# A change to a kernel

A Trainium2 kernel in raw Bass. Each change is traced through the code before it is run; then its result is given, and at the end why.

## The inputs

From the reference program:

~~~python
D_MODEL = 1024
BATCH = 1
SEQ = 256
DEPTH = 2
GDN_HEADS = 4
GDN_DK = 128
GDN_DV = 128
GDN_CHUNK = 64
CONV_K = 4
MLA_HEADS = 8
MLA_Q_LORA = 384
MLA_KV_LORA = 256
MLA_NOPE = 128
MLA_ROPE = 64
MLA_DV = 128
ROPE_THETA = 10000.0
Q_BLOCK = 128
LRU_WIDTH = 512
LRU_BLOCKS = 8
LRU_BW = LRU_WIDTH // LRU_BLOCKS
RG_C = 8.0
RMS_EPS = 1e-6
L2_EPS = 1e-6
GDN_WIDTH = GDN_HEADS * GDN_DV
MLA_WIDTH = MLA_HEADS * MLA_DV
MIX_WIDTH = GDN_WIDTH + MLA_WIDTH + LRU_WIDTH
MLA_QK = MLA_NOPE + MLA_ROPE
IN_SPLITS = (GDN_HEADS * GDN_DK, GDN_HEADS * GDN_DK, GDN_WIDTH, GDN_HEADS, GDN_HEADS, GDN_WIDTH,
             MLA_Q_LORA, MLA_KV_LORA, MLA_ROPE, MLA_WIDTH,
             LRU_WIDTH, LRU_WIDTH)
IN_WIDTH = sum(IN_SPLITS)
CHUNK = 64
N_MEM = 256
N_A_LAYERS = DEPTH // 2
N_B_LAYERS = DEPTH - N_A_LAYERS
MAIN_WIDTH = 3 * D_MODEL // 4
MEM_WIDTH = D_MODEL // 4
MIX_WIDTH_2 = MAIN_WIDTH + MEM_WIDTH
HG_HEAD_DIM = 128
HG_HEADS = MAIN_WIDTH // HG_HEAD_DIM
FOX_HEAD_DIM = 64
def setup_inputs(seed=0):
    out = dict(first_inputs(seed))
    for name, value in second_inputs(seed + 1).items():
        if name != "x":
            out[name + "_2"] = value
    return out
def setup_inputs(seed=0):
    import zlib
    import numpy as np
    out = dict(_drawn_inputs(seed))
    spreads = {}
    factors = {'norm_gain': 5.493,
     'gdn_out_norm': 8.0,
     'mla_q_norm': 8.0,
     'mla_kv_norm': 8.0,
     'lru_conv_b': 2.764,
     'lru_b_r': 8.0,
     'lru_b_i': 8.0,
     'final_norm': 4.451,
     'ffn1_norm_2': 4.717,
     'mix_norm_2': 3.845,
     'mem_norm_2': 8.0,
     'mem_q_gain_2': 8.0,
     'mem_k_gain_2': 8.0,
     'hgrn_o_gain_2': 5.598,
     'fox_q_gain_2': 22.896,
     'kv_norm_2': 8.0,
     'fox_f_bias_2': 5.795,
     'fox_k_gain_2': 8.0,
     'ffn2_norm_2': 5.61}
    for name, (base, spread) in spreads.items():
        noise = np.random.default_rng([zlib.crc32(name.encode()), seed]).standard_normal(out[name].shape)
        drawn = base * np.exp(spread * noise) if base else spread * noise
        out[name] = __import__('jax').numpy.asarray(drawn.astype(out[name].dtype))
    for name, factor in factors.items():
        out[name] = (out[name] * factor).astype(out[name].dtype)
    return out
~~~

## The kernel

This version passes the check below. Parts that the changes do not touch are left out, as marked.

~~~python
from contextlib import ExitStack
import numpy as np
import concourse.bass as bass
from concourse import mybir
F32 = mybir.dt.float32
F32R = mybir.dt.float32r
U32 = mybir.dt.uint32
ALU = mybir.AluOpType
ACT = mybir.ActivationFunctionType
AX = mybir.AxisListType.X
P = 128
S = 256
# ... lines 13 to 27 left out
OFF = dict(gq=0, gk=512, gv=1024, ab=1536, gz=1544, mq=2056, mkv=2440, mkr=2696, mz=2760, lx=3784, lz=4296)
CONST = {}
def constant_array():
# ... lines 31 to 51 left out
    put("ones", np.ones((P, P)))
    put("ones64", (i[:, None] // 64) == (i[None, :] // 64))
    rot = np.zeros((P, P))
    for b in (0, 64):
        for m in range(32):
            rot[b + m + 32, b + m] = -1.0
            rot[b + m, b + m + 32] = 1.0
    put("rot", rot)
    inv = (np.float32(1.0) / (np.float32(10000.0) ** (np.arange(0, ROPE, 2, dtype=np.float32) / np.float32(ROPE)))).astype(np.float32)
    ang = (np.arange(S, dtype=np.float32)[:, None] * inv[None, :]).astype(np.float32)
    ang = np.concatenate([ang, ang], 1).T
    put("cos", np.concatenate([np.cos(ang)] * 2, 0))
    put("sin", np.concatenate([np.sin(ang)] * 2, 0))
    put("minus_row", np.concatenate([-np.eye(12), np.zeros((20, 12)), -np.eye(12)], 0))
    return np.concatenate(cols, 1)
VEC = {}
def vector_array(p):
    cols = []
    def put(name, a):
        VEC[name] = (sum(c.shape[1] for c in cols), a.shape[1])
        cols.append(np.ascontiguousarray(a, np.float32))
    def feat(v):
        return v.reshape(-1, P).T
    def rows(v):
        return np.broadcast_to(v[None, :], (P, v.shape[0]))
    def twice(v):
        return np.concatenate([v, v])[:, None]
    for l in range(2):
        put(f"norm_gain{l}", feat(p["norm_gain"][l]))
        put(f"gdn_conv{l}", p["gdn_conv_w"][l].reshape(4, 12, P).transpose(2, 1, 0).reshape(P, 48))
        put(f"dt_bias{l}", rows(p["gdn_dt_bias"][l]))
        put(f"a_log{l}", rows(p["gdn_a_log"][l]))
        put(f"gdn_out_norm{l}", feat(p["gdn_out_norm"][l]))
        put(f"mla_norm{l}", np.concatenate([feat(p["mla_q_norm"][l]), feat(p["mla_kv_norm"][l])], 1))
        put(f"lru_conv{l}", p["lru_conv_w"][l].reshape(4, 4, P).transpose(2, 1, 0).reshape(P, 16))
        put(f"lru_conv_b{l}", feat(p["lru_conv_b"][l]))
        put(f"b_r{l}", feat(p["lru_b_r"][l]))
        put(f"b_i{l}", feat(p["lru_b_i"][l]))
        put(f"a_param{l}", feat(p["lru_a_param"][l]))
        for n in ("ffn1_norm", "mix_norm", "mem_norm", "ffn2_norm"):
            put(f"{n}{l}", feat(p[n + "_2"][l]))
        put(f"mem_q_gain{l}", twice(p["mem_q_gain_2"][l]))
        put(f"mem_k_gain{l}", twice(p["mem_k_gain_2"][l]))
    put("hgrn_lb", feat(p["hgrn_lb_logits_2"][0]))
    put("hgrn_o_gain", feat(p["hgrn_o_gain_2"][0]))
    put("fox_q_gain", twice(p["fox_q_gain_2"][0]))
    put("fox_k_gain", twice(p["fox_k_gain_2"]))
    put("kv_norm", feat(p["kv_norm_2"]))
    put("fox_f_bias", rows(p["fox_f_bias_2"]))
    return np.concatenate(cols, 1)
def lru_array(p):
    out = np.zeros((2, P, 2, 4, P), np.float32)
    for g, name in enumerate(("lru_w_r", "lru_w_i")):
        w = p[name].reshape(2, 4, 2, 64, 64)
        for half in range(2):
            a = slice(64 * half, 64 * half + 64)
            out[:, a, g, :, a] = w[:, :, half].transpose(0, 2, 1, 3)
    return out.reshape(2, P, 1024)
PAIRS = DFF // 256
LABEL = dict(pt="pv", gdn_u="gdn_o", gdn_w="gdn_o", gdn_n="gdn_o", sc="att")
def ffn_of(st):
    return st[:2]
def schedule():
    out = []
    for l in range(2):
        out.append(("norm", f"n{l}", "x", f"norm_gain{l}"))
        out.append(("ab", l))
        def proj(name, j=0):
            return ("proj", l, name, j)
# ... lines 121 to 127 stand in the diff
                  8: ([("ukv", l, 0, 0)], [("ukv", l, 0, 1)]), 16: ([("ukv", l, 1, 0)], [("ukv", l, 1, 1), rots[0]]),
                  32: ([rots[1]], [proj("mz", 0)]), 64: ([rots[2]], [("sc", f"m{l}", 0)])}
        out += [("tri", l, 0, 1), ("trid", l, 0, 1), proj("gz", 1), ("tri", l, 1, 1), ("trid", l, 1, 1)]
        m = f"m{l}"
        for s in LEVELS[1:]:
            for n in range(2):
                out += [("tri", l, n, s)] + beside[s][n] + [("trid", l, n, s)]
        out += [("gdn_u", l, 0), ("att", m, 0), ("sm", m, 0), proj("mz", 1), ("gdn_o", l, 0), rots[3], rots[4], ("gdn_u", l, 1), ("pt", m, 0)]
        out += [("sc", m, 1), ("gdn_w", l), ("att", m, 1), ("gdn_n", l, 0), ("sm", m, 1), proj("mz", 2), ("pv", m, 0), ("gdn_o", l, 1)]
        out += [("pt", m, 1), ("att", m, 2), ("gdn_n", l, 1), ("pv", m, 1), ("sm", m, 2), ("parts", f"h{l}", "c", "a"), ("parts", f"h{l}", ("b", 0))]
        out += [proj("mz", 3), ("pt", m, 2), ("att", m, 3), ("pv", m, 2), ("sm", m, 3), ("gate", l, 3), ("parts", f"h{l}", ("b", 1))]
        o = ("outp", f"h{l}", 16)
        out += [(*o, 0, 2), ("parts", f"h{l}", ("b", 2)), (*o, 2, 3), ("pt", m, 3), (*o, 3, 4), ("pv", m, 3), ("parts", f"h{l}", ("b", 3)), (*o, 4, 16)]
    out.append(("final",))
    for l in range(2):
        mem_norm = (f"mm{l}", "mem", f"mem_norm{l}")
        first = ("norm", f"f1{l}", "x", f"ffn1_norm{l}")
        out += [first if l == 0 else ("norm_in", *first[1:]), ("ffn", f"f1{l}", 0, 5), ("norm_front", *mem_norm)]
        for i in range(KD // 2):
            out += [("ffn", f"f1{l}", 5 + i, 6 + i), ("norm_part", *mem_norm, i)]
        out += [("ffn", f"f1{l}", 9, PAIRS), ("memkv", l)]
        out += [("norm", f"mix{l}", "x", f"mix_norm{l}")]
        if l == 0:
            out += [("pa", "f", 0), ("memke", 0), ("pa", "f", 1), ("pa", "f", 2), ("pa", "q", 0), ("hg_f",), ("memkn", 0), ("pa", "q", 1)]
            out += [("pa", "q", 2), ("hg_q",), ("pa", "i", 0), ("hg_d",), ("hg_level", 1), ("pa", "i", 1), ("hg_level", 2), ("pa", "qm", 0)]
            out += [("hg_level", 4), ("memq", 0), ("hg_level", 8), ("pa", "i", 2), ("att", "e0", 0), ("hg_level", 16), ("att", "e0", 1), ("sm", "e0", 0)]
            out += [("pa", "g", 0), ("pt", "e0", 0), ("hg_level", 32), ("pv", "e0", 0), ("sm", "e0", 1), ("hg_level", 64), ("pa", "g", 1)]
            out += [("hg_g",), ("hg_kdT",), ("pt", "e0", 1), ("pa", "g", 2), ("hg_state",), ("pv", "e0", 1), ("parts", "s0", "m"), ("hg_o", 0)]
            out += [("hg_n", 0), ("parts", "s0", ("o", 0, 0), ("o", 0, 1)), ("outp", "s0", 8, 0, 2), ("hg_o", 1), ("outp", "s0", 8, 2, 3)]
            out += [("hg_n", 1), ("outp", "s0", 8, 3, 5), ("parts", "s0", ("o", 1, 0), ("o", 1, 1)), ("outp", "s0", 8, 5, 8)]
        else:
            out += [("memke", 1), ("pb", "qm", 0), ("pb", "q", 0), ("memkn", 1), ("memq", 1), ("pb", "q", 1), ("att", "e1", 0), ("sm", "e1", 0)]
            out += [("pb", "q", 2), ("fox_q", 0), ("pt", "e1", 0), ("att", "e1", 1), ("fox_q", 1), ("fox_q", 2), ("pv", "e1", 0), ("sm", "e1", 1)]
            out += [("att", "x", 0), ("pb", "g", 0), ("pt", "e1", 1), ("sm", "x", 0), ("pb", "g", 1), ("pt", "x", 0), ("att", "x", 1), ("pv", "e1", 1)]
            out += [("pv", "x", 0), ("sm", "x", 1), ("pb", "g", 2), ("parts", "s1", "m"), ("pt", "x", 1), ("att", "x", 2), ("pv", "x", 1)]
            out += [("sm", "x", 2), ("outp", "s1", 8, 0, 1), ("pt", "x", 2), ("att", "x", 3), ("pv", "x", 2), ("sm", "x", 3), ("outp", "s1", 8, 1, 2)]
            out += [("pt", "x", 3), ("parts", "s1", ("x", 0), ("x", 1)), ("att", "x", 4), ("pv", "x", 3), ("sm", "x", 4), ("outp", "s1", 8, 2, 3)]
            out += [("pt", "x", 4), ("parts", "s1", ("x", 2), ("x", 3)), ("att", "x", 5), ("sm", "x", 5), ("outp", "s1", 8, 3, 4), ("pv", "x", 4)]
            out += [("pt", "x", 5), ("pv", "x", 5), ("outp", "s1", 8, 4, 5), ("parts", "s1", ("x", 4), ("x", 5)), ("outp", "s1", 8, 5, 8)]
        out += [("norm", f"f2{l}", "x", f"ffn2_norm{l}"), ("ffn", f"f2{l}", 0, PAIRS)]
        if l == 0:
            out += [("norm", "kv", "x", "kv_norm"), ("pk", "v", 0), ("pk", "k", 0), ("pk", "f", 0), ("pk", "k", 1), ("pkt",), ("fox_s",), ("pk", "k", 2), ("fox_d",)]
            out += [("pk", "v", 1), ("fox_e",), ("fox_k", 0, 1, 2)]
            out += [("norm_turn", "f11", "x", "ffn1_norm1"), ("pk", "v", 2)]
    return out
def outp_steps(id):
    if id[0] == "h":
        pairs = [(b, t) for b in (6, 7, 0, 1, 2) for t in range(NT)]
        return pairs + [(b, t) for t in range(NT) for b in (3, 4, 5)]
    if id == "s0":
        return [(3, 0), (3, 1), (0, 0), (1, 0), (2, 0), (0, 1), (1, 1), (2, 1)]
    return [(3, 0), (3, 1), (0, 0), (1, 0), (0, 1), (2, 0), (1, 1), (2, 1)]
def outp_parts(id, b, t):
    if id[0] == "h":
        return ["a"] if b < 2 else ["c"] if b > 5 else [("b", b - 2)]
    if b == 3:
        return ["m"]
    return [("o", t, b // 2)] if id == "s0" else [("x", 2 * b), ("x", 2 * b + 1)]
def weight_blocks(w):
    out = []
    def cols(key, a, c0, c1):
        out.append((key, [(a.rearrange("(k p) n -> p k n", p=P)[:, :, c0:c1], 0, c1 - c0)], (a.shape[0] // P, c1 - c0)))
    def heads(key, a, c0):
        src = a.rearrange("(k p) n -> p k n", p=P)[:, :, c0:c0 + 384].rearrange("p k (h c) -> p k h c", h=2)
        pieces = [(src[:, :, h, 0:NOPE], NOPE * h, NOPE * h + NOPE) for h in range(2)]
        pieces += [(src[:, :, h, NOPE:192], 256 + ROPE * h, 256 + ROPE * h + ROPE) for h in range(2)]
        out.append((key, pieces, (a.shape[0] // P, 384)))
    for st in schedule():
# ... lines 196 to 199 left out
        elif kind == "proj":
# ... lines 201 to 247 left out
        self.at = {}
# ... lines 249 to 256 left out
    def wait_ge(self, name, value):
        if self.waited.get(name, 0) < value:
            self.eng.wait_ge(self.sems(name), value)
            self.waited[name] = value
    def mark(self, *keys, frees=None, used=None):
        n = self.count[self.sem] = self.count.get(self.sem, 0) + 1
        for key in keys + ((("used", used),) if used is not None else ()):
            assert key not in self.new.at or self.new.at[key][0] == self.sem, key
            self.new.at[key] = (self.sem, n)
        if frees is not None:
            self.new.freed.setdefault(frees, []).append((self.sem, n))
        return self.sems(self.sem), 1
    def last(self):
        return self.sem, self.count[self.sem]
def two_blocks(nc, w, out, old):
# ... lines 272 to 299 left out
        last = {split_no[(base, b)]: n for n, (b, _) in enumerate(steps)}
# ... lines 301 to 305 left out
    with ctx:
        sem_of = {}
        def sems(name):
            if name not in sem_of:
                sem_of[name] = ctx.enter_context(nc.semaphore(name))
            return sem_of[name]
        def at(key):
            return old.at[key] if old.at else ("counting", 1)
        def sb(name, shape, dtype=F32):
            return ctx.enter_context(nc.sbuf_tensor(name, shape, dtype))
        ncon = w["const"].shape[1]
        nvec = w["vec"].shape[1]
        const = sb("const", [P, ncon])
        vec = sb("vec", [P, nvec])
        x = sb("x", [P, NT, D])
        over_raw = ExitStack()
        ring = over_raw.enter_context(nc.sbuf_tensor("ring", [P, RING, SLOT], F32))
        over_raw.close()
        rest = sb("weights_rest", [P, RING, SLOT], F32R)
        small = sb("small", [P, 384])
        sb("half_line", [P, 16])
        xT = sb("xT", [P, KD, 2, S], F32R)
        sb("rest_of_lines", [P, 48])
        ARENA = 28464 + 80
        xh, xl = xT[:, :, 0], xT[:, :, 1]
        wh = sb("weights_high", [P, HIGHS, SLOT], F32R)
        over_raw = ExitStack()
        arena = over_raw.enter_context(nc.sbuf_tensor("arena", [P, ARENA], F32))
        over_raw.close()
        first_half = ExitStack()
        arena_parts = first_half.enter_context(nc.sbuf_tensor("arena_parts", [P, ARENA], F32R))
        PB = [ctx.enter_context(nc.psum_tensor(f"bank{i}", [P, 512], F32)) for i in range(8)]
        def C(name, rows=P):
            a, b = CONST[name]
            return const[0:rows, a:b]
        def V(name):
            a, n = VEC[name]
            return vec[:, a:a + n]
        ident = C("ident")
        ones = C("ones")
        def pick(h, at):
            return ident[at:at + 4, at + h:at + h + 1].to_broadcast([4, P])
        top = [0]
        def view(*dims, at=None, parts=False):
            n = int(np.prod(dims))
            if at is None:
                at = top[0]
                top[0] += n
                assert top[0] <= ARENA, top[0]
            v = (arena_parts if parts else arena)[:, at:at + n]
            names = "abcd"[:len(dims)]
            if len(dims) > 1:
                v = v.rearrange(f"p ({' '.join(names)}) -> p {' '.join(names)}", **dict(zip(names[1:], dims[1:])))
            return v
        cin0 = top[0]
        cin = view(16, 3 + S)
        qn = view(8, S, at=cin0)
        vv = view(NT, D, at=cin0 + 8 * S)
        cq0 = top[0]
        cq = view(16, S)
        kn = view(8, S, at=cq0)
        qr_q = view(4, S, at=cq0 + 8 * S)
        ptbuf = view(2, 2, 2, P, at=cq0 + 8 * S)
        top[0] += 16
        mixed_l = view(16, S, at=top[0], parts=True)
        mixed = view(16, S)
        top[0] += 48
        mqkv_l = view(5, S, at=top[0], parts=True)
        mqkv = view(5, S)
        mqkv_h = view(5, S, at=top[0], parts=True)
        qp = view(5, S)
# ... lines 377 to 386 stand in the diff
        xs = view(NT, D, at=tt0)
        pbuf = view(2, 2, 2, S, at=tt0)
        final_gain = view(D, at=top[0])
        U = view(2, 4, P)
        final_sq = view(D, at=top[0])
        AM = view(2, 4, P)
        l_r, l_i, l_t, l_s = (view(4, S, at=tt0 + 4 * S * i) for i in range(4))
        St = view(4, P, at=top[0])
        eg = view(4, P)
        kdec = view(4, P)
# ... lines 397 to 402 stand in the diff
        first_half.close()
        over_raw = ExitStack()
        ring_more = over_raw.enter_context(nc.sbuf_tensor("ring_more", [P, 1, SLOT], F32))
        over_raw.close()
        rest_more = sb("weights_rest_more", [P, 1, SLOT], F32R)
        hh, hl = (sb(n, [P, 2, 2, S], F32R) for n in ("hidden_high", "hidden_rest"))
        ARENA = 24208 + 128
        over_raw = ExitStack()
        arena = over_raw.enter_context(nc.sbuf_tensor("arena2", [P, ARENA], F32))
        over_raw.close()
        arena_parts = sb("arena2_parts", [P, ARENA], F32R)
        top[0] = 0
        xs2 = view(NT, D)
        pb2 = view(2, 2, 2, S, at=0)
        pt2 = view(2, 2, 2, P)
        up = view(2, S, at=top[0])
        sq2 = view(2, 2, S)
        rn2 = view(2, 2, S)
        sg = view(2, 2, S)
        km = view(2, S)
        qm = view(2, S)
        vm = view(NT, 256)
        top[0] += 16
        mix2_l = view(8, S, at=top[0], parts=True)
        memT_l = mix2_l
        mix2 = view(8, S)
        top[0] += 48
        qf = view(6, S)
        fT = arena[0:12, top[0]:top[0] + S]
        spans = view(6 * S)
        hk = view(6, S)
        kf = view(6, S, at=top[0])
        vf = view(NT, 768, at=top[0] + 6 * S)
        hE = view(6, S)
        hX = view(6, S)
        mem = view(NT, D, at=top[0])
        ST = view(12, P)
        hv = view(NT, 768)
        memT_h = view(KD, S, at=top[0] + 16, parts=True)
        kdT = view(6, P)
        SC = view(12, 64, at=top[0])
        hS = view(6, P)
        top[0] += KD * S - 12 * P + 64
        D_parts = view(P + S, at=top[0], parts=True)
        top[0] += P + S
        minus_row = view(12, at=top[0], parts=True)
        top[0] += 12
        ident_parts = view(P, at=top[0], parts=True)
        top[0] += P
        diag_parts = view(P, at=top[0], parts=True)
        top[0] += P
        assert top[0] <= ARENA
        col = [0]
        def scol(*dims):
            n = int(np.prod(dims))
            v = small[:, col[0]:col[0] + n]
            col[0] += n
            if len(dims) > 1:
                names = "abcd"[:len(dims)]
                v = v.rearrange(f"p ({' '.join(names)}) -> p {' '.join(names)}", **dict(zip(names[1:], dims[1:])))
            return v
        ss = scol(2)
        rstd = scol(2)
        ssg = scol(2)
        floor = scol(2)
        rstd_final = scol(2)
        beta = scol(2, 4)
        gg = scol(2, 4)
        gcol = scol(2, 4)
# ... lines 472 to 518 left out
        before = dict(zip(norms, [None] + norms))
# ... lines 520 to 543 left out
        GATES = {"gz": 0, "mz": 4, "lz": 12}
# ... lines 545 to 615 left out
        def _(eng):
# ... lines 617 to 647 left out
            def mm(o, a, b, first=True, last=True):
                return eng.matmul(o, a, b, start=first, stop=last)
# ... lines 650 to 711 left out
                if fresh[0] != id:
                    fresh[:] = [id, 0]
            def need_slice(n):
                if fresh[0] and fresh[1] == n:
                    pe.wait_ge(*at(("xl", fresh[0], SLICES[n])))
                    fresh[1] += 1
            def ab_of_tokens(t):
                key = ("ab", 1)
                b, wv, m = PB[new.bank[key]], landed(key), ROPE + 8
                for n, k in enumerate(SLICES):
                    pe.wait_ge(*at(("xl", "n1", t, k)))
                    if k >= 4:
                        second_half(key)
                    for i, (a, z) in enumerate(products(wv, [xh, xl])):
                        ins = mm(b[0:m, t * P:t * P + P], a[:, k, 0:m], z[:, k, t * P:t * P + P],
                                 n == 0 and i == 0, n == KD - 1 and i == 2)
                return ins
            def st_ab(st):
                if st[1]:
                    ab_of_tokens(1).then_inc(*pe.mark(st, used=st))
                    return
                need_xT(f"n{st[1]}")
                feature_major(st, st, landed(st), [(0, ROPE + 8)], KD, [xh, xl])
            def st_abt(st):
                l = st[1]
                pe.wait_ge(*at(("abT", l)))
                b = group(st)
                for t in range(NT):
                    ins = mm(b[:, t * 8:t * 8 + 8], rows[ROPE:ROPE + 8, 0, t * P:t * P + P], ident[ROPE:ROPE + 8, ROPE:ROPE + 8])
                ins.then_inc(*pe.mark(st))
            def st_proj(st):
                wv = landed(st)
                n = blocks[block_no[st]][2][1]
                feature_major(st, st, wv, [(c, P) for c in range(0, n, P)], KD, [xh, xl])
            def st_lru(st):
                l = st[1]
                wv = landed(st)[0]
                for i in range(4):
                    pe.wait_ge(*at(("conv", l, 12 + i)))
                    b = group(("lru", l, i))
                    for g in range(2):
                        ins = mm(b[:, g * S:g * S + S], wv[:, g, i * P:i * P + P], cq[:, 12 + i, :])
                    ins.then_inc(*pe.mark(("lru", l, i), **dict(used=st) if i == 3 else {}))
            def st_decay(st):
                l = st[1]
                eng.wait_ge(sems("const_in"), 16)
                pe.wait_ge(*at(("gbeta", l)))
                tri = C("tri")
                b = group(("gcol", l))
                for t in range(2):
                    mm(b[:, t * 4:t * 4 + 4], tri[:, 0:P], gg[:, t, :])
                    ins = mm(b[0:4, 8 + t * P:8 + t * P + P], gg[:, t, :], tri[:, 0:P])
                ins.then_inc(*pe.mark(("gcol", l)))
                b = group(("brow", l))
                for t in range(2):
                    ins = mm(b[32:36, t * P:t * P + P], beta[:, t, :], ident)
                ins.then_inc(*pe.mark(("brow", l)))
            def st_decay_b(st):
                l = st[1]
                pe.wait_ge(*at(("rows", l)))
                for p in range(H_G // 2):
                    bg, bb = group(("gb", l, p)), group(("bb", l, p))
                    for f in range(2):
                        part = slice(f * S, f * S + S)
                        mm(bg[:, part], pick(2 * p + f, 0), rows[0:4, 0, :])
                        ins = mm(bb[:, part], pick(2 * p + f, 32), rows[32:36, 1, :])
                    ins.then_inc(*pe.mark(("gb", l, p)))
            def st_l2(st):
                _, l, half = st
# ... lines 781 to 787 stand in the diff
                    b = group(("vT", l, n))
                    pe.wait_ge(*at(("silu", l, 2)))
                    for h in range(4):
                        ins = eng.transpose(b[:, h * P:h * P + P], cq[:, 8 + h, n * P:n * P + P], ident)
                    ins.then_inc(*pe.mark(("vT", l, n)))
            def st_mla_norm(st):
                l = st[1]
                b = group(("mn", l))
                pe.wait_ge(*at(("msq", l, 0)))
                for i in range(3):
                    mm(b[:, 0:S], ones, l_sq(i), i == 0, i == 2)
                for i in range(2):
                    ins = mm(b[:, S:2 * S], ones, l_sq(3 + i), i == 0, i == 1)
                ins.then_inc(*pe.mark(("mn", l)))
            def st_gdn_a(st):
                _, l, n = st
                tok = slice(n * P, n * P + P)
                for p in range(4):
                    pe.wait_ge(*at(("qk", l, p)))
                b = group(("kT", l, n))
                for h in range(4):
                    ins = eng.transpose(b[:, h * P:h * P + P], cq[:, 4 + h, tok], ident)
                ins.then_inc(*pe.mark(("kT", l, n)))
                b = group(("G", l, n))
                for h in range(4):
                    ins = mm(b[:, h * P:h * P + P], cq[:, 4 + h, tok], cq[:, 4 + h, tok])
                ins.then_inc(*pe.mark(("G", l, n)))
                b = group(("Q", l, n))
                for h in range(4):
                    ins = mm(b[:, h * P:h * P + P], cq[:, 4 + h, tok], cq[:, h, tok])
                ins.then_inc(*pe.mark(("Q", l, n)))
            def st_tri(st):
                _, l, n, s = st
                if s == 1:
                    return
                pe.wait_ge(*at(("AM", l, n, s)))
                pe.wait_ge(*at(("T", l, n, s // 2)))
                b = group(("U", l, n, s))
                for h in range(4):
                    for at_rows, at_cols in quarters(s):
                        o = b[at_rows, h * P:h * P + P][:, at_cols]
                        ins = mm(o, AM[:, n, h, at_rows], TT[:, n, 0, h, at_cols])
                ins.then_inc(*pe.mark(("U", l, n, s)))
            def st_trid(st):
                _, l, n, s = st
                if s == 1:
                    pe.wait_ge(*at(("AM", l, n, s)))
                    b = group(("D", l, n, 1, 0))
                    for h in range(4):
                        ins = eng.transpose(b[:, h * P:h * P + P], AM[:, n, h, :], ident)
                    ins.then_inc(*pe.mark(("D", l, n, 1, 0)))
                    return
                pe.wait_ge(*at(("Us", l, n, s)))
                for z in range(2) if s < LEVELS[-1] else (1,):
                    b = group(("D", l, n, s, z))
                    for h in range(4):
                        for at_rows, at_cols in quarters(s, True):
                            o = b[at_rows, h * P:h * P + P][:, at_cols]
                            if z == 0:
                                ins = mm(o, TT[:, n, 1, h, at_rows], U[:, n, h, at_cols])
                            else:
                                ins = mm(o, U[:, n, h, at_rows], TT[:, n, 1, h, at_cols])
                    ins.then_inc(*pe.mark(("D", l, n, s, z)))
            def st_gdn_u(st):
                _, l, n = st
                pe.wait_ge(*at(("TTb", l, n)))
                pe.wait_ge(*at(("vtm", l, n)))
                b = group(("u", l, n))
# ... lines 856 to 892 left out
            def st_gdn_n(st):
# ... lines 894 to 896 left out
                mm(b[:, :], ones, sq[:, n, :, :].rearrange("p a b -> p (a b)")).then_inc(*pe.mark(("on", l, n)))
# ... lines 898 to 1297 left out
            def st_hg_n(st):
# ... lines 1299 to 1301 left out
                for g, (a, m) in enumerate(((0, 4), (4, 2))):
                    pe.wait_ge(*at(("hosq", n, g)))
                    b = group(("hon", n, g), among=range(4))
                    mm(b[:, 0:m * P], ones, sq2[:, g, :, :].rearrange("p a b -> p (a b)")[:, 0:m * P]).then_inc(*pe.mark(("hon", n, g)))
            def st_fox_norm(st):
                z = st[0][-1]
                for p in st[1:]:
                    pe.wait_ge(*at((f"f{z}sq", p)))
# ... lines 1310 to 1318 left out
            PEX = dict(gate=None, lru_b=None, lru_c=None, silu=None, decay_b=st_decay_b, vT=st_vT, norm=st_norm, ab=st_ab, abt=st_abt, parts=None, hg_n=st_hg_n, proj=st_proj, lru=st_lru, decay=st_decay, l2=st_l2, mla_norm=st_mla_norm,
# ... lines 1320 to 1329 left out
        def _(eng):
            ac = Steps(eng, "act", sems, new)
            table = [None]
            TABLE = {ACT.Exp: "natural_log_exp_and_others", ACT.Ln: "natural_log_exp_and_others", ACT.Silu: "silu",
# ... lines 1334 to 1531 left out
            def st_silu(st):
# ... lines 1533 to 1535 left out
                A(cq[:, 4 * g:4 * g + 4, :], cq[:, 4 * g:4 * g + 4, :], ACT.Silu).then_inc(*ac.mark(("silu", l, g)))
# ... lines 1537 to 1584 left out
            def st_l2(st):
                _, l, half = st
                for p in (2 * half, 2 * half + 1):
                    g = ("l2", l, p)
# ... lines 1589 to 1592 left out
            def st_vT(st):
                l = st[1]
                for n in range(2):
                    g = ("vT", l, n)
# ... lines 1597 to 1624 left out
            def st_gdn_o(st):
                _, l, n = st
                if n == 0:
                    copy(St, ("S", l), ps(("S", l), 4, P), ("St", l))
                g = ("o", l, n)
                copy(sq[:, n], g, ps(g, 2, S), ("osq", l, n), func=ACT.Square)
# ... lines 1631 to 1832 left out
            X = dict(gate=st_gate, lru_b=st_lru_b, lru_c=st_lru_c, silu=st_silu, decay_b=st_decay_b, vT=st_vT,
                     norm=st_norm, ab=st_ab, abt=st_abt, parts=st_parts, hg_n=st_hg_n, proj=st_proj, lru=st_lru, decay=st_decay, l2=st_l2, mla_norm=st_mla_norm,
# ... lines 1835 to 1846 left out
        def _(eng):
# ... lines 1848 to 1850 left out
            def split_until(n, ahead=0, more=0):
                n = 2 * min(reach((pieces[0] + 1) // 2, n, ahead) if ahead else n, len(split)) + more
                while pieces[0] < n:
# ... lines 1854 to 1861 left out
                    TTs(rest_slot(b)[:, part], raw_slot(b)[:, part], high_slot(key)[:, part].bitcast(F32),
                        ALU.subtract).then_inc(*dv.mark(("rest", key, z)))
# ... lines 1864 to 1900 left out
            def st_norm_front(st):
# ... lines 1902 to 1904 left out
                if id == "mm0":
                    z = V("hgrn_lb")
                    TTs(lb[:, 0, :], z, z, ALU.subtract).then_inc(*dv.mark(("lbm",)))
# ... lines 1908 to 1913 left out
                    TTs(lb[:, 4, :], lb[:, 3, :], lb[:, 3, :], ALU.subtract).then_inc(*dv.mark())
# ... lines 1915 to 1924 left out
            def st_norm_back(st):
# ... lines 1926 to 1940 left out
                for k in slices_of(st):
# ... lines 1942 to 1944 left out
                    STT(out=low[:, k, :], in0=src, scalar=gain, in1=high[:, k, :].bitcast(F32), op0=ALU.mult,
                        op1=ALU.subtract).then_inc(*dv.mark(("xl", id, k), frees=("nt", id, k // 2)))
                if st in taken:
                    split_until(taken[st] + 2)
            def st_parts(st):
                id = st[1]
                for part in st[2:]:
                    (whole, high, low), _ = part_of(id, part)
                    dv.wait_ge(*at(("part_high", id, part)))
                    TTs(low, whole, high.bitcast(F32), ALU.subtract).then_inc(*dv.mark(("part", id, part)))
# ... lines 1955 to 2051 left out
            def st_mla_norm(st):
# ... lines 2053 to 2057 left out
                for z, rows_ in enumerate((slice(0, 3), slice(3, 5))):
                    dv.wait_ge(*at(("mlah", l, z)))
                    TTs(mqkv_l[:, rows_, :], mqkv[:, rows_, :], mqkv_h[:, rows_, :].bitcast(F32), ALU.subtract).then_inc(*dv.mark(("mlan", l)))
# ... lines 2061 to 2078 left out
            def st_trid(st):
                _, l, n, s = st
                if s == 1:
                    dv.wait_ge(*at(("AM", l, n, 1)))
                    TTs(TT[:, n, 1], over(ident, 4), AM[:, n], ALU.subtract).then_inc(*dv.mark())
                    g = ("D", l, n, 1, 0)
                    dv.wait_ge(*at(g))
                    TTs(TT[:, n, 0], over(ident, 4), ps(g, 4, P), ALU.subtract).then_inc(*dv.mark(("T", l, n, 1), frees=g))
                    return
                for z in range(2) if s < LEVELS[-1] else (1,):
                    g = ("D", l, n, s, z)
                    dv.wait_ge(*at(g))
                    for at_rows, at_cols in quarters(s, True):
                        T = TT[at_rows, n, z, :, at_cols]
                        TTs(T, T, ps(g, 4, P)[at_rows, :, at_cols], ALU.subtract).then_inc(*dv.mark(("T", l, n, s), frees=g))
                if s == LEVELS[-1]:
                    dv.wait_ge(*at(("T", l, n, s)))
# ... lines 2096 to 2101 left out
            def st_gdn_w(st):
# ... lines 2103 to 2105 left out
                TTs(U[:, 1], U[:, 1], ps(("wS", l), 4, P), ALU.subtract).then_inc(*dv.mark(("vn", l, 1), frees=("wS", l)))
            def st_gdn_n(st):
# ... lines 2108 to 2111 left out
                dv.wait_ge(*at(("gate", l, "gz", 0)))
                dv.wait_ge(*at(("gate", l, "gz", 1)))
# ... lines 2114 to 2118 left out
                if n == 0:
                    dv.wait_ge(*at(("gate", l, "lz", 0)))
                    dv.wait_ge(*at(("gate", l, "lz", 1)))
# ... lines 2122 to 2203 left out
            def add_and_norm(st, id):
                gain = next(nx[3] for nx in sched if nx[0] == "norm" and nx[1] == id)
                n = (pieces[0] + 1) // 2 + 1
                def slices(t, ks):
                    for k in ks:
# ... lines 2209 to 2219 left out
                        STT(out=xl[:, k, to], in0=src, scalar=g, in1=xh[:, k, to].bitcast(F32), op0=ALU.mult,
                            op1=ALU.subtract).then_inc(*dv.mark(("xl", id, t, k), frees=("nt", id, t, k // 2)))
# ... lines 2222 to 2333 left out
            def hidden_rest(id, j):
                dv.wait_ge(*at((id, "hh", j)))
                if j:
                    TTs(hl[:, j % 2], sg[:, j % 2], hh[:, j % 2].bitcast(F32), ALU.subtract).then_inc(*dv.mark((id, "h", j)))
                    return
                g = (id, "hT", j)
                TTs(hl[:, j % 2], ps(g, 2, S), hh[:, j % 2].bitcast(F32), ALU.subtract).then_inc(*dv.mark((id, "h", j), frees=g))
# ... lines 2341 to 2368 left out
            def st_fox_e(st):
# ... lines 2370 to 2372 left out
                TTs(low, ps(g, S)[32:44, :], low.bitcast(F32), ALU.subtract).then_inc(*dv.mark(frees=g))
# ... lines 2374 to 2424 left out
                    dv.wait_ge(*at(gk))
                    if s == LEVELS[-1]:
                        eng.tensor_copy(ST[0:64, 4 * g:4 * g + 4, 64:P], ps(gk, 4, P)[0:64, :, 64:P]).then_inc(*dv.mark(("ST",), frees=gk))
                        dv.wait_ge(*dv.last())
                        continue
                    mask = over(C(f"block{s}").bitcast(U32), 4)
                    eng.copy_predicated(SC[:, 4 * g:4 * g + 4, :], mask, ps(gk, 4, P)[:, :, 0:64]).then_inc(*dv.mark(("SC", s), frees=gk))
                    dv.wait_ge(*dv.last())
            def st_hg_n(st):
                n = st[1]
                for g, (a, m) in enumerate(((0, 4), (4, 2))):
                    gk = ("ho", n, g)
                    dv.wait_ge(*at(gk))
                    dv.wait_ge(*at(("horn", n, g)))
                    dv.wait_ge(*at(("gate", "pa", 2) if g else ("gates",)))
                    r = rn2[:, g, :, :].rearrange("p a b -> p (a b)")[:, 0:m * P].rearrange("p (a b) -> p a b", a=m)
                    TTs(r, ps(gk, m, P), r, ALU.mult).then_inc(*dv.mark(frees=gk))
                    dv.wait_ge(*dv.last())
                    mm_ = mix2[:, a:a + m, n * P:n * P + P]
                    STT(out=mm_, in0=r, scalar=V("hgrn_o_gain")[:, 0:1], in1=mm_, op0=ALU.mult, op1=ALU.mult).then_inc(*dv.mark(("hom", n, g)))
            def st_fox_norm(st):
                z = st[0][-1]
                buf = qf if z == "q" else kf
                for p in st[1:]:
                    dv.wait_ge(*at((f"f{z}rn", p)))
                    for i in range(2):
                        b = buf[:, 2 * p + i, :]
                        STT(out=b, in0=b, scalar=V(f"fox_{z}_gain")[:, 0:1], in1=rn2[:, p % 2, i, :],
                                    op0=ALU.mult, op1=ALU.mult).then_inc(*dv.mark((f"{z}f", p)))
            X = dict(gate=None, lru_b=st_lru_b, lru_c=st_lru_c, silu=None, decay_b=st_decay_b, vT=None,
                     norm=st_norm, ab=st_ab, abt=st_abt, parts=st_parts, hg_n=st_hg_n, proj=st_proj, lru=st_lru, decay=st_decay, l2=st_l2, mla_norm=st_mla_norm,
                     gdn_a=st_gdn_a, tri=None, trid=st_trid, gdn_u=None, gdn_w=st_gdn_w, gdn_n=st_gdn_n, sc=None, gdn_o=None, uq=st_uq, rot=st_rot, ukv=st_ukv, att=st_att, sm=st_sm, pt=None, pv=st_pv,
                     outp=st_outp, final=None, ffn=st_ffn, norm_front=st_norm_front, norm_part=st_norm_back, memkv=st_memkv,
                     norm_turn=None, norm_in=st_norm_back, memkn=st_memkn, memq=st_memq, pa=st_px, pb=st_px, pk=st_px,
                     memke=None, hg_q=st_hg_q, hg_kdT=None, hg_g=None, hg_d=st_hg_d,
                     hg_f=st_hg_f, hg_state=None, hg_level=st_hg_level, hg_o=None, fox_q=st_fox_norm,
                     fox_k=st_fox_norm, pkt=st_pkt, fox_s=st_fox_s, fox_d=None, fox_e=st_fox_e)
            for st in sched:
                dv.stage(LABEL.get(st[0], st[0]), st)
                if X[st[0]]:
                    X[st[0]](st)
        @block.gpsimd
        def _(eng):
            po = Steps(eng, "pool", sems, new)
            po.stage("init")
            eng.memset(small[:, 382:383], EPS).then_inc(*po.mark())
            po.wait_ge(*po.last())
            eng.memset(small[:, 383:384], float(-0.5 * np.log(128.0))).then_inc(*po.mark())
            po.wait_ge(*po.last())
            eng.memset(small[:, 381:382], float(-np.log(8.0))).then_inc(*po.mark())
            po.wait_ge(*po.last())
            eng.memset(lf, 0.0).then_inc(*po.mark(("consts",)))
            po.wait_ge(*po.last())
            eng.memset(cin[:, :, 0:3], 0.0).then_inc(*po.mark(("pads", 0)))
            po.wait_ge(*po.last())
            eng.wait_ge(sems("const_in"), 16)
            T = eng.tensor_tensor
            for st in sched:
                kind = st[0]
                po.stage(kind, st)
                if kind == "norm" and st[1] == "n1":
                    po.wait_ge(*at(("outp_x", "h0")))
                    eng.memset(cin[:, :, 0:3], 0.0).then_inc(*po.mark(("pads", 1)))
                    po.wait_ge(*po.last())
                elif kind == "l2":
                    _, l, half = st
                    for p in (2 * half, 2 * half + 1):
                        po.wait_ge(*at(("silu", l, p // 2)))
# ... lines 2493 to 2499 stand in the diff
                    for j in range(2):
                        po.wait_ge(*at(("mqkv", l, "mq", j)))
                    T(qp[:, 0:3, :], mqkv[:, 0:3, :], mqkv[:, 0:3, :], ALU.mult).then_inc(*po.mark())
                    po.wait_ge(*at(("mqkv", l, "mkv", 0)))
                    T(qp[:, 3:5, :], mqkv[:, 3:5, :], mqkv[:, 3:5, :], ALU.mult).then_inc(*po.mark(("msq", l, 0)))
                    po.wait_ge(*po.last())
                elif kind == "gdn_a" :
                    _, l, n = st
                elif kind == "tri":
                    _, l, n, s = st
                    po.wait_ge(*at(("AT", l, n)))
                    if s == 2:
                        po.wait_ge(*at(("T", l, n, 1)))
                    elif s > 1:
                        po.wait_ge(*at(("U", l, n, s // 2)))
                    else:
                        po.wait_ge(*at(("lhs", l)))
                    T(AM[:, n], AT[:, n], over(C(f"level{s}"), 4), ALU.mult).then_inc(*po.mark(("AM", l, n, s)))
                elif kind == "memkv" and st[1] == 0:
                    po.wait_ge(*at(("xs", "mm0", 1)))
                    eng.memset(ST[64:P, :, 0:64], 0.0).then_inc(*po.mark(("ST_zero",)))
                    po.wait_ge(*po.last())
                elif kind == "memke":
                    l = st[1]
                    po.wait_ge(*at(("kmr", l)))
                    T(sq2[:, 0], km, km, ALU.mult).then_inc(*po.mark(("mksq", l)))
                    po.wait_ge(*po.last())
                elif kind == "memq":
                    l = st[1]
                    po.wait_ge(*at(("qmr", l)))
                    T(sq2[:, 1], qm, qm, ALU.mult).then_inc(*po.mark(("mqsq", l)))
                    po.wait_ge(*po.last())
                elif kind in ("fox_q", "fox_k"):
                    z = kind[-1]
                    buf = qf if z == "q" else kf
                    for p in st[1:]:
                        po.wait_ge(*at(("pb" if z == "q" else "pk", z, "raw", p)))
                        if p >= 2:
                            po.wait_ge(*at((f"f{z}n", p - 2)))
                        elif z == "q":
                            po.wait_ge(*at(("mqn" if p else "mkn", 1)))
                        c = buf[:, 2 * p:2 * p + 2, :]
                        T(sq2[:, p % 2], c, c, ALU.mult).then_inc(*po.mark((f"f{z}sq", p)))
                        po.wait_ge(*po.last())
    return new
_BIG = ["x", "w_in", "mla_w_uq", "mla_w_ukv", "w_out", "final_norm", "ffn1_w_gate_2", "ffn1_w_up_2", "ffn1_w_down_2",
        "w_mem_kv_2", "w_in_a_2", "w_in_b_2", "w_kv_2", "w_out_2", "ffn2_w_gate_2", "ffn2_w_up_2", "ffn2_w_down_2"]
def kernel(**inputs):
    import concourse.bacc as bacc
    from concourse.bass_utils import run_bass_kernel_spmd
    p = {k: np.ascontiguousarray(v) for k, v in inputs.items()}
    arrays = {name: p[name] for name in _BIG}
    arrays["mem"] = p["mem_2"]
    arrays["const"] = constant_array()
    arrays["vec"] = vector_array(p)
    arrays["lru"] = lru_array(p)
    known = Known()
    for _ in range(2):
        nc = bacc.Bacc("TRN2", target_bir_lowering=False, num_devices=1)
        w = {n: nc.dram_tensor(f"in_{n}", a.shape, mybir.dt.from_np(a.dtype), kind="ExternalInput").ap()
             for n, a in arrays.items()}
        out = nc.dram_tensor("out", (1, S, D), F32, kind="ExternalOutput").ap()
        known = two_blocks(nc, w, out, known)
    r = run_bass_kernel_spmd(nc, [{f"in_{n}": a for n, a in arrays.items()}], core_ids=[0])
    return r.results[0]["out"]
~~~

## The check

Each version is built for the chip and then run in the instruction-level simulator with its race detector on. The run must end, and the outputs must be finite and agree with the reference within bounds. A version can fail by a data race, a semaphore race, a deadlock, NaN or inf, wrong values, a read of memory that it has not written, or a refusal by the build. The simulator fills memory that was never written with NaN and refuses most reads of bytes that still belong to an earlier tile. The race detector takes semaphore waits and drains, with what follows from them, as order. Queue order serves between TensorE's matmuls and transposes, except in the row-tile case below; on another engine it does not order a compute instruction's write after an earlier compute instruction's read, whatever the distance. It also counts as data races, when nothing orders them, two engines on one PSUM bank and 32-partition quadrant, reads included; two matmuls from different row tiles of one tiling mode into one bank and quadrant; and two Pool instructions in which different Q7 cores both read or both write the same 16 partitions, the cores being counted from each operand's start partition. A wait on an engine's compute instruction covers its earlier compute instructions. Most reads of SBUF or PSUM bytes last written under another tensor's name are refused, padding included.

## Change 1, to the kernel above

~~~diff
--- before.py
+++ after.py
@@ -121,7 +121,7 @@
         out += [proj("lx", 0), ("abt", l), proj("lx", 1), proj("mq", 0), proj("gq", 0), ("lru", l), proj("mq", 1)]
         out += [proj("gq", 1), ("lru_b", l), proj("mkv"), ("silu", l, 0), proj("gk", 0), ("lru_c", l), ("mla_norm", l)]
         out += [proj("gk", 1), ("l2", l, 0), ("decay", l), proj("gv", 0), ("silu", l, 1), proj("lz", 0), ("decay_b", l), proj("gv", 1)]
-        out += [("l2", l, 1), proj("lz", 1), ("silu", l, 2), proj("gz", 0), ("vT", l)]
+        out += [proj("lz", 1), ("l2", l, 1), ("silu", l, 2), proj("gz", 0), ("vT", l)]
         out += [("gdn_a", l, n) for n in range(2)]
         rots = [("rot", l, i) for i in (4, 0, 1, 2, 3)]
         beside = {2: ([("uq", l, 0)], [("uq", l, 1)]), 4: ([("uq", l, 2)], [("uq", l, 3)]),
@@ -377,10 +377,12 @@
         qr_k = view(1, S)
         top[0] += 16
         mixed_h = view(16, S, at=top[0], parts=True)
+        ones_parts = view(P, at=top[0], parts=True)
         ktm = view(2, 4, P)
         vtm = view(2, 4, P)
         ET = view(2, 4, P)
         AT = view(2, 4, P)
+        sq_high = view(2, 2, S, at=top[0], parts=True)
         attn = view(2, 4, P)
         tt0 = top[0]
         TT = view(2, 2, 4, P)
@@ -397,6 +399,7 @@
         rows = view(2, S, at=top[0])
         wT = view(4, P)
         qg = view(4, P)
+        sq_rest = view(2, 2, S, at=top[0], parts=True)
         sq = view(2, 2, S)
         rn = view(2, 2, S)
         hybrid_top = top[0]
@@ -781,7 +784,8 @@
                 for p in (2 * half, 2 * half + 1):
                     pe.wait_ge(*at(("sq", l, p)))
                     b = group(("l2", l, p))
-                    mm(b[:, :], ones, sq[:, p % 2, :, :].rearrange("p a b -> p (a b)")).then_inc(*pe.mark(("l2", l, p)))
+                    mm(b[:, :], ones_parts, sq_high[:, p % 2, :, :].rearrange("p a b -> p (a b)"), True, False)
+                    mm(b[:, :], ones_parts, sq_rest[:, p % 2, :, :].rearrange("p a b -> p (a b)"), False, True).then_inc(*pe.mark(("l2", l, p)))
             def st_vT(st):
                 l = st[1]
                 for n in range(2):
@@ -2493,7 +2497,12 @@
                         if p >= 2:
                             po.wait_ge(*at(("l2", l, p - 2)))
                         c = cq[:, 2 * p:2 * p + 2, :]
-                        T(sq[:, p % 2], c, c, ALU.mult).then_inc(*po.mark(("sq", l, p)))
+                        if p == 0:
+                            T(ones_parts, ones, ones, ALU.mult).then_inc(*po.mark(("ones_parts", l)))
+                        T(sq[:, p % 2], c, c, ALU.mult).then_inc(*po.mark(("squared", l, p)))
+                        T(sq_high[:, p % 2], c, c, ALU.mult).then_inc(*po.mark(("sq_high", l, p)))
+                        po.wait_ge(*po.last())
+                        T(sq_rest[:, p % 2], sq[:, p % 2], sq_high[:, p % 2].bitcast(F32), ALU.subtract).then_inc(*po.mark(("sq", l, p)))
                         po.wait_ge(*po.last())
                 elif kind == "mla_norm":
                     l = st[1]
~~~

### Trace

1. The diff, hunk by hunk.
- Schedule: `proj("lz", 1)` now precedes `("l2", l, 1)`. This touches engine orders and bank rotation.
- Arena: `ones_parts`, 128 columns at the start of `ktm`, and `sq_high`, 1024 columns at the start of `attn`. Both are under the name `arena_parts`.
- Arena: `sq_rest`, 1024 columns at the start of `sq`, again under `arena_parts`.
- PE `st_l2`: one matmul per p becomes two, accumulating in one bank.
- Pool `l2`: `ones_parts` is written once at p = 0. Then come `sq`, `sq_high`, a wait and `sq_rest`, with new keys `squared`, `sq_high` and `ones_parts`.

2. Schedule move. Do the weights arrive in another order? Projection entries stand as lz1, gz0 before and after, because `l2` carries no weight block, so the block order is unchanged. `("silu", l, 1)` still precedes and `("silu", l, 2)` still follows. `l2` half 1 covers p = 2, 3 and needs `("silu", l, 1)`, as `po.wait_ge(*at(("silu", l, p // 2)))` says. The printed loops of PE, DVE and Pool walk one `sched`, so a bank taken by lz1 is freed by consumers that reach lz1 before they reach l2. `group` and the gate steps are left out. No printed line creates a backward wait: lz1's weights and `xh`, `xl` come from earlier stages, not from l2.

3. Space. All three new views pass `at=top[0]`, and `view` advances `top[0]` only when `at is None`. The arena layout therefore neither moves nor grows. Call the start of `mixed_h` T. `mixed_h` is [T, T+4096), exactly `ktm`, `vtm`, `ET` and `AT` at 1024 each. `ones_parts` is [T, T+128). `sq_high` is [T+4096, T+5120), exactly `attn`, and stops at `tt0`, where `xs`, `pbuf` and `l_r` begin. `sq_rest` equals `sq`, while `rows` takes 512 columns at `wT`, below `qg`. No scratch of the LRU or decay rows is overlapped.

4. Pool, l = 0, p = 0. It waits on `silu` 0, then writes `ones_parts` from the constant `ones`. `const_in` was awaited by Pool at its init with `eng.wait_ge(sems("const_in"), 16)`. It then writes `sq[:, 0]` and `sq_high[:, 0]`, which lie in disjoint bytes. Both products start at partition 0, so each Q7 core handles its own partitions.

Could the subtraction read unfinished products? `po.wait_ge(*po.last())` stands after `sq_high`, and a wait on that instruction covers the earlier two. This matters because the race detector takes semaphore waits and drains, not Pool's queue order, as order between the products and the subtraction.

5. The subtraction writes `sq_rest[:, 0]` over `sq[:, 0]`. Input 0 and the output have the same element order and the same address, so each position is replaced only by its own difference. The names also check: `sq` was last written under `arena` and is read under it; `sq_high` was last written under `arena_parts`, and its bitcast view is read under that; the result is written under `arena_parts`. The key `("sq", l, p)` now sits on this last write, so a PE wait on it also covers `ones_parts` and `sq_high`.

6. p = 1 uses half 1 of each buffer, with no pending reader in this layer. At p = 2 Pool waits on `("l2", l, 0)` and reuses half 0. That mark is attached to the second matmul, after the first in PE order, so both reads of `sq_high[:, 0]` and `sq_rest[:, 0]` are finished. Pool's own read of `sq_high[:, 0]` was ended by the closing `po.wait_ge(*po.last())`. At p = 3 the same holds with `("l2", l, 1)`. `ones_parts` is not rewritten at p = 1, 2, 3, and p = 2, 3 still read it. The bytes thus have to survive from half 0 to half 1, across `decay`, `decay_b` and the projections.

7. Does anything between write `ktm` or `attn`? Printed PE code for `decay` writes only banks. The ACT and DVE bodies of `decay_b` are left out. They could prepare `ET` and `AT`, which lie at T+2048 and T+3072, outside both new views. The `kT` source for `ktm` is transposed only in `st_gdn_a`, after l2 half 1, and a consumer waiting on `("kT", l, n)` is after every l2 matmul. The product `Q`, which `attn` most naturally needs, is made there too. A write of `attn` in `decay_b` would clash, but no printed line shows one; this remains the unseen spot.

8. The matmul. `ones_parts` [128,128] and a moving [128,512] are both F32R in SBUF; the output is one 2 KiB bank. The flags are True, False and then False, True, so the first clears and overwrites and the second adds, as the skill's PSUM page describes for `first_mm`. Both matmuls are on one full-array tile. The group wait precedes both, and the only increment is on the second, so no reader sees the partial sum.

9. Values. `sq_high` is c·c in the reduced F32R form, `sq_rest` the remainder rounded again, and 1.0 is exact. Two products thus restore the square closely, more finely than a single F32R product. `EPS` and later steps are unchanged. Is a Pool output of F32R legal? The Trainium skill does not say anything against it: PSUM is not involved, and every operand is 4-byte and aligned. Pool printed only F32 outputs before, so a builder refusal cannot be fully excluded. Writing F32R as the output dtype is what DVE already does for `hl`.

10. The input `cq` pair p is now read twice by Pool. DVE's in-place scaling follows from the l2 result, hence from `("sq", l, p)`, whose instruction is later than both reads. The middle bodies are left out, but the PE link is printed.

11. Layer 1. Pool's p = 0 write lands on bytes used in layer 0 as `mixed_h`, `ktm` and `attn`. Pool at norm `n1` waits `("outp_x", "h0")`, and silu of layer 1 depends on PE projections issued after every layer 0 matmul. Reads of those bytes by PE are covered by that later PE completion. Reuse of `sq` by gdn norms starts with ACT's `copy(sq[:, n], ...)` under `arena`, which rewrites the full half before `st_gdn_n` reads it. So no stale name survives there. In layer 1 `mixed_h` is again written by the parts stage before outp reads it.

12. Keys. `("squared", l, p)`, `("sq_high", l, p)` and `("ones_parts", l)` are each marked once, so the assert in `mark` holds. Counts grow alike in both build passes, and PE's wait on `("sq", l, p)` is looked up by key.

13. Weighing. No certain fault was found. The riskiest access is `sq_rest` in place over `sq`, closed by `po.wait_ge(*po.last())` before it. Next are `ones_parts` and `sq_high` living across `decay_b` in bytes of `ktm` and `attn`, followed by the new Pool output dtype. The forecast is a pass, with a race or wrong values from an unseen `attn` write as the main alternative.

Verdict before the run: it passes the check (chance of passing: 77 in 100).

### Result

The version passed the check.

## Why change 1 passed

A near version failed with a data race:

~~~text
RaceCondition: Single-core race (core 0)
WRITE(arena_parts) without proper synchronization with prior op READ(arena) which is DVE instruction #86, but this WRITE is only synchronized with DVE instructions through #85.
Prior Instruction I-14448 : DVE TensorScalarPtr wait:S[act_lru_b]>=5 out=[dt.float32@arena_set+22400:[[28544, 128], [1, 1024]]] in=[dt.float32@arena_set+23424:[[28544, 128], [1, 1024]], 1, dt.float32@arena_set+22400:[[28544, 128], [1, 1024]]] op0=AluOpType.add reverse0=False op1=AluOpType.mult reverse1=False apply_transpose=False is_tensor_scalar_addr=False is_scalar_tensor_tensor=True is_tensor_tensor_scan=False negate_second_output=False  update:S[dve_lru_b]++1
[cut]
~~~

From that version to this one:

~~~diff
--- before.py
+++ after.py
@@ -383,4 +383,5 @@
         ET = view(2, 4, P)
         AT = view(2, 4, P)
+        sq_high = view(2, 2, S, at=top[0], parts=True)
         attn = view(2, 4, P)
         tt0 = top[0]
@@ -391,5 +392,4 @@
         U = view(2, 4, P)
         final_sq = view(D, at=top[0])
-        sq_high = view(2, 2, S, at=top[0], parts=True)
         AM = view(2, 4, P)
         l_r, l_i, l_t, l_s = (view(4, S, at=tt0 + 4 * S * i) for i in range(4))
~~~

The easiest place to break was where `sq_high` lies. With `c` the first half of the queries, Pool writes it at p = 0 after waiting only on `("silu", l, 0)`, while DVE may still run `lru_b` over the scratch `l_r, l_i, l_t, l_s`, four blocks of 1024 from `tt0`.

Adding up the printed views gives `mixed_h` at 15232, `attn` at 19328 and `tt0` at 20352. The passing line places `sq_high` before `attn = view(2, 4, P)`, so it covers 19328 to 20352 and ends exactly where `l_r` starts.

In the near version it stood before `AM`, at 20352 + 2048 + 1024 = 23424, which is `l_s`. The message shows a DVE instruction reading `arena_set+23424` and working in place on +22400, which is `l_t`, under `update:S[dve_lru_b]`. The write was ordered only through DVE #85, not #86. The cut message does not name the writer; likely it is Pool's `T(sq_high[:, p % 2], c, c, ALU.mult)`.

The rule, from the message and the stated check, is that a compute instruction's write needs waits or drains that cover the earlier read. The passing version adds no wait; it chooses bytes that `lru_b` scratch does not use.

On a chip. No chip run of this version is shown, and a pass in the simulator leaves that open.

The trace in hindsight. The forecast was right. Step 3 decided it: `sq_high` "stops at `tt0`", and no LRU scratch is overlapped. The recount agrees, 19328 + 1024 = 20352. Step 13 did not name that placement against `lru_b` as the main risk, and ranked the in-place `sq_rest` first.

False: step 2, "The printed loops of PE, DVE and Pool walk one `sched`". Only the DVE and Pool loops are printed; PE's is left out.

Steps 2, 7 and 10 rested on left-out lines: the gates, `group`, the bodies of `decay_b` and the `cq` scaling. The pass settles, for the checker, the doubts over an `attn` write in `decay_b` and over Pool's F32R output.

To carry over. When a new buffer is laid over arena bytes and written by another engine, add up its columns and compare them with every view there, with or without `at=`, including scratch of a stage that may still be running; then find the wait or drain that covers the earlier reads and writes of those bytes.
